# A change to a kernel

A Trainium2 kernel in raw Bass. Each change is traced through the code before it is run; then its result is given, and at the end why.

## The inputs

From the reference program:

~~~python
D_MODEL = 1024
BATCH = 1
SEQ = 1024
DEPTH = 2
DEC_BATCH = 1
DEC_SEQ = 256
PAST_LEN = 128
GRID_W = 64
HD = 64
H_A = 4
Q_LORA = 256
KV_LORA = 128
NOPE_A = 64
ROPE_A = 32
V_A = 64
H_B = 4
DIL_PATTERNS = ((128, 1), (512, 4), (2048, 16))
N_BUCKETS = 32
MAX_DISTANCE = 1024
H_C = 8
KV_C = 2
D_MIX = H_A * V_A + H_B * HD + H_C * HD
IN_SIZES = (Q_LORA, KV_LORA, ROPE_A, H_B * HD, H_B * HD, H_B * HD, H_C * HD, KV_C * HD, KV_C * HD)
N_IN = sum(IN_SIZES)
D_FF = 2816
CONV_W = 3
Q_BLOCK = 128
ROPE_THETA = 10000.0
EPS = 1e-6
kernel_name = 'hybrid_parallel_encoder'
_drawn_inputs = setup_inputs
def setup_inputs(seed: int = 0) -> dict:
    key = jax.random.key(seed)
    ks = jax.random.split(key, 20)
    f32 = jnp.float32
    def nrm(k, shape, scale):
        return jax.random.normal(k, shape, f32) * scale
    def gain(k, shape):
        return 1.0 + 0.05 * jax.random.normal(k, shape, f32)
    return {
        'x_prompt': nrm(ks[0], (BATCH, SEQ, D_MODEL), 1.0),
        'x_sample': nrm(ks[1], (DEC_BATCH, DEC_SEQ, D_MODEL), 1.0),
        'rel_bias': nrm(ks[2], (N_BUCKETS, H_B), 0.5),
        'norm_mix_pre': gain(ks[3], (DEPTH, D_MODEL)),
        'norm_mix_post': gain(ks[4], (DEPTH, D_MODEL)),
        'w_in': nrm(ks[5], (DEPTH, D_MODEL, N_IN), D_MODEL ** -0.5),
        'q_lora_norm': gain(ks[6], (DEPTH, Q_LORA)),
        'w_uq': nrm(ks[7], (DEPTH, Q_LORA, H_A * (NOPE_A + ROPE_A)), Q_LORA ** -0.5),
        'kv_norm': gain(ks[8], (DEPTH, KV_LORA)),
        'w_ukv': nrm(ks[9], (DEPTH, KV_LORA, H_A * (NOPE_A + V_A)), KV_LORA ** -0.5),
        'c_q_norm': gain(ks[10], (DEPTH, HD)),
        'c_k_norm': gain(ks[11], (DEPTH, HD)),
        'w_out': nrm(ks[12], (DEPTH, D_MIX, D_MODEL), D_MIX ** -0.5),
        'norm_ffn_pre': gain(ks[13], (DEPTH, D_MODEL)),
        'norm_ffn_post': gain(ks[14], (DEPTH, D_MODEL)),
        'w_up': nrm(ks[15], (DEPTH, D_MODEL, 2 * D_FF), D_MODEL ** -0.5),
        'conv_w': nrm(ks[16], (DEPTH, CONV_W, 2 * D_FF), CONV_W ** -0.5),
        'conv_b': nrm(ks[17], (DEPTH, 2 * D_FF), 0.01),
        'w_down': nrm(ks[18], (DEPTH, D_FF, D_MODEL), D_FF ** -0.5),
    }
def setup_inputs(seed=0):
    import zlib
    import numpy as np
    out = dict(_drawn_inputs(seed))
    spreads = {}
    factors = {'conv_b': 4.592}
    for name, (base, spread) in spreads.items():
        noise = np.random.default_rng([zlib.crc32(name.encode()), seed]).standard_normal(out[name].shape)
        drawn = base * np.exp(spread * noise) if base else spread * noise
        out[name] = __import__('jax').numpy.asarray(drawn.astype(out[name].dtype))
    for name, factor in factors.items():
        out[name] = (out[name] * factor).astype(out[name].dtype)
    return out
~~~

## The kernel

This version passes the check below. Parts that the changes do not touch are left out, as marked.

~~~python
import math
from contextlib import ExitStack
import numpy as np
import concourse.bass as bass
from concourse import mybir
from concourse.alu_op_type import AluOpType as ALU
F32 = mybir.dt.float32
F32R = mybir.dt.float32r
ACT = mybir.ActivationFunctionType
AX = mybir.AxisListType
P = 128
D = 1024
DEPTH = 2
SEGS = ((0, 1024), (1024, 256))
T = 1280
BLOCKS = ((0, 512), (512, 512), (1024, 256))
KC = D // P
NT = T // P
H_A, H_B, H_C = 4, 4, 8
HEADS = H_A + H_B + H_C
# ... lines 21 to 24 left out
N_DIST = 2048
XO_EARLY = 5
GW = 1920
VL_COLS = 66
LOG_SET = "natural_log_exp_and_others"
ROW_WINDOW = 65
ROW_PITCH = 72
QAN, QAR, KAN, KAR, VA = 0, 256, 384, 640, 672
QB, KB, VB = 928, 1184, 1440
QC, KC_ROW, VC = 1696, 2208, 2336
Z_ROWS = 2464
# ... lines 36 to 46 left out
    c.ident = take("ident", [P, P])
# ... lines 48 to 132 left out
    c.q1 = [take("q1_0", [P, T], F32R), q1_1, q1_2]
    c.q2 = [take("q2_0", [P, T], F32R), q2_1, take("q2_2", [P, T], F32R)]
    c.k1 = [take("k1_0", [P, T], F32R), k1_1]
    c.k2 = [take("k2_0", [P, T], F32R), k2_1]
    c.vh = [take(f"vh{i}", [P, NT, P], F32R) for i in range(2)]
    c.vl = [take(f"vl{i}", [P, NT, VL_COLS], F32R) for i in range(2)]
    at[0] = max(at[0], projections_end)
    c.rq = take("rq", [P, T])
    c.rk = take("rk", [P, T])
    c.vt = take("vt", [P, T])
    c.ph = [take(f"ph{i}", [P, 512], F32R) for i in range(4)]
    c.pl = [take(f"pl{i}", [P, 512], F32R) for i in range(4)]
    c.mx = take("mx", [P, 8, 2])
# ... lines 146 to 158 left out
    c.gl = [nc.alloc_sbuf_tensor_at(f"gl{i}", [P, GW], F32R, offset=h_at + (8 * i + 5) * chunk + 4 * GW) for i in range(2)]
    c.ps = nc.alloc_psum_tensor("ps", [P, 8 * 512], F32)
def bank(c, b, w=512, rows=slice(0, P), off=0):
    return c.ps[rows, b * 512 + off:b * 512 + off + w]
# ... lines 163 to 179 stand in the diff
def unit_psum(c, half, t0=0, t1=T, rows=slice(0, P)):
    return c.ps[rows, half * 1536 + t0:half * 1536 + t1]
GAIN_ROWS = [("norm_mix_pre", 0, 8, G_MIX_PRE), ("norm_mix_post", 8 * DEPTH, 8, G_MIX_POST),
             ("norm_ffn_pre", 16 * DEPTH, 8, G_FFN_PRE), ("norm_ffn_post", 24 * DEPTH, 8, G_FFN_POST),
             ("q_lora_norm", 32 * DEPTH, 2, G_QL), ("kv_norm", 34 * DEPTH, 1, G_KV),
             ("c_q_norm", 35 * DEPTH, 1, G_CQ), ("c_k_norm", 36 * DEPTH, 1, G_CK)]
# ... lines 186 to 191 left out
        def sem(name):
            return ex.enter_context(nc.semaphore(name))
# ... lines 194 to 255 left out
def turn_input(nc, c):
    TB = 5
    with ExitStack() as ex:
        def sem(name):
            return ex.enter_context(nc.semaphore(name))
# ... lines 261 to 264 left out
        with nc.Block() as block:
            @block.sync
            def _(sp):
                for t in range(4, NT):
                    sp.wait_ge(turned, 2 * (t - 3))
                    src = c.x_prompt[0, t * P:(t + 1) * P, :] if t < 8 else c.x_sample[0, (t - 8) * P:(t - 7) * P, :]
# ... lines 271 to 321 left out
        def sem(name):
            return ex.enter_context(nc.semaphore(name))
# ... lines 324 to 360 left out
        def sem(name):
            return ex.enter_context(nc.semaphore(name))
# ... lines 363 to 421 left out
def add_normed(nc, c, L, post_gain, pre_gain=None, next_unit=None):
# ... lines 423 to 428 left out
    with ExitStack() as ex:
        def sem(name):
            return ex.enter_context(nc.semaphore(name))
# ... lines 432 to 441 left out
        with nc.Block() as block:
# ... lines 443 to 593 left out
            def _(pool):
# ... lines 595 to 603 left out
                def low(b):
                    t0, w = BLOCKS[b]
                    for k in range(KC):
                        if k not in LOW_ON_DVE:
                            pool.wait_ge(hi_done, KC * b + k + 1)
                            pool.tensor_tensor(c.hl[:, k, t0:t0 + w], c.xo[k][:, t0:t0 + w], c.hh[:, k, t0:t0 + w].bitcast(F32),
                                               ALU.subtract).then_inc(lo_pool, 1)
# ... lines 611 to 616 left out
                add(2)
                low(1)
                low(2)
        end_phase(nc, [late, summed, logged, root, scaled, added_pool, added_dve, squared, new_summed, new_logged, new_root,
# ... lines 621 to 628 stand in the diff
    return c.w_out[bass.ds(L, 1), :, n * P:n * P + P].rearrange("a (k p) n -> p (a k) n", p=P)
def up_unit(c, L, i, unit):
    col = (i * 2 + unit // 2) * P + (unit % 2) * D_FF
    return c.w_up[bass.ds(L, 1), :, bass.ds(col, P)].rearrange("a (k p) n -> p (a k) n", p=P)
def first_units(pe, c, blocks, unit):
    for b in blocks:
        t0, w = BLOCKS[b]
# ... lines 636 to 638 left out
def load_weights(sp, c, n, dst, src, raw_arrived, w_lo, ready=0):
    if n >= 2 + ready:
        sp.wait_ge(w_lo, n - 1 - ready)
    sp.dma_start(dst, src).then_inc(raw_arrived[n % 2], 16)
def split_hi(act, c, n, raw_arrived, w_used, w_hi, part=lambda t: t[:], arrivals=None, ready=0, done=0):
# ... lines 644 to 648 left out
def split_lo(pool, c, n, w_hi, w_lo, part=lambda t: t[:], ready=0):
    pool.wait_ge(w_hi, n + 1 - ready)
    pool.tensor_tensor(part(c.wl[n % 2]), part(c.raw[n % 2]), part(c.wh[n % 2]).bitcast(F32), ALU.subtract).then_inc(w_lo, 1)
def latent_projections(nc, c, L):
# ... lines 653 to 657 left out
    with ExitStack() as ex:
        def sem(name):
            return ex.enter_context(nc.semaphore(name))
        raw_arrived = [sem("raw_arrived0"), sem("raw_arrived1")]
        w_hi, w_lo, w_used = sem("w_hi"), sem("w_lo"), sem("w_used")
# ... lines 663 to 665 left out
        cos_done, roped = sem("cos_done"), sem("roped")
        stored = [sem(f"stored{i}") for i in range(3)]
        with nc.Block() as block:
            @block.sync
            def _(sp):
# ... lines 671 to 673 left out
                for k in range(2):
                    src = c.w_uq[bass.ds(L, 1), k * P:k * P + P, :].rearrange("a p (h n) -> (a p) h n", h=H_A)
# ... lines 676 to 679 left out
                src = c.w_ukv[bass.ds(L, 1), :, :].rearrange("a p (h n) -> (a p) h n", h=H_A)
# ... lines 681 to 698 left out
            def _(pe):
# ... lines 700 to 724 left out
                for j, (unit, col, chunks, row) in enumerate(outs):
# ... lines 726 to 730 left out
                    pairs = [tuple(wide[unit](t[unit % 2])[:, i * row_len + col:i * row_len + col + P] for t in (c.wh, c.wl)) + (k,)
# ... lines 732 to 805 left out
            def _(dve):
# ... lines 807 to 830 left out
                rope(6, slice(0, 32), 0, 0)
                low_latent(2)
                dve.wait_ge(roped, 1)
                rope(9, slice(0, P), 1, 1)
        end_phase(nc, raw_arrived + [w_hi, w_lo, w_used, tables, unit_done, evacuated, squared, aux_done, aux_read_act,
                                     aux_read_dve, root, normed, lat_hi, lat_lo, cos_done, roped] + stored)
# ... lines 837 to 843 stand in the diff
        raw_arrived = [sem("raw_arrived0"), sem("raw_arrived1")]
        w_hi, w_lo, w_used = sem("w_hi"), sem("w_lo"), sem("w_used")
        tables, evacuated, squared, unit_sum, turned = sem("tables"), sem("evacuated"), sem("squared"), sem("unit_sum"), sem("turned")
        sum_read, turn_read, root, cos_done, added, roped = (sem("sum_read"), sem("turn_read"), sem("root"), sem("cos_done"),
                                                             sem("added"), sem("roped"))
        stored, head0 = [sem(f"stored{i}") for i in range(3)], sem("head0")
        with nc.Block() as block:
            @block.sync
            def _(sp):
                sp.wait_ge(c.latents_stored, 16 * 3)
                for dst, row, n in ((c.rq[0:64, :], QAN, 64), (c.rq[64:96, :], QAR, 32), (c.rk[0:64, :], KAN, 64),
                                    (c.rk[64:96, :], KAR, 32), (c.vt[0:64, :], VA, 64)):
                    sp.dma_start(dst, c.s_z[row:row + n, :]).then_inc(head0, 16)
                sp.dma_start(c.cos[:], c.d_cos_c).then_inc(tables, 16)
                sp.dma_start(c.sin[:], c.d_sin_c).then_inc(tables, 16)
                def store(n):
                    if n in ROPED:
                        sp.wait_ge(roped, n - ROPED[0] + 1)
                    else:
                        sp.wait_ge(evacuated, n + 1)
                    done = stored[n % 3] if n < UNITS - 3 else c.heads_stored
                    sp.dma_start(c.s_z[rows[n]:rows[n] + P, :], c.stage[n % 3][:]).then_inc(done, 16)
                for n in range(2, UNITS):
# ... lines 867 to 877 stand in the diff
                    r = n - ROPED[0]
                    t0, w = BLOCKS[b]
                    pe.wait_ge(evacuated, n + 1)
                    if 3 * r + b >= 1:
                        pe.wait_ge(sum_read, 3 * r + b)
                    pe.matmul(bank(c, 6, w), c.block_ones[:], c.psq[n % 2][:, t0:t0 + w], start=True, stop=True).then_inc(unit_sum, 1)
# ... lines 884 to 889 stand in the diff
                        pe.wait_ge(evacuated, n - 1)
                    if n - 1 in ROPED:
# ... lines 892 to 898 stand in the diff
                def roots(n, blocks):
                    r = n - ROPED[0]
                    for b in blocks:
                        t0, w = BLOCKS[b]
                        x = 3 * r + b
                        act.wait_ge(unit_sum, x + 1)
                        if r >= 1:
                            act.wait_ge(roped, r)
# ... lines 907 to 915 stand in the diff
                    elif n == 0:
                        act.wait_ge(c.latents_stored, 16 * 3)
                    if n in ROPED:
                        if n >= ROPED[2]:
                            act.wait_ge(unit_sum, 3 * (n - ROPED[1]))
                        act.activation(c.psq[n % 2][:], unit_psum(c, n % 2), ACT.Square).then_inc(squared, 1)
                        g = G_CK if rows[n] == KC_ROW else G_CQ
                        act.activation(c.stage[n % 3][:], unit_psum(c, n % 2), ACT.Identity, scale=c.gain[:, g:g + 1]).then_inc(evacuated, 1)
                    else:
                        act.activation(c.stage[n % 3][:], unit_psum(c, n % 2), ACT.Copy, scale=0.125 if n < 2 else 1.0).then_inc(evacuated, 1)
                    if n + 2 < UNITS:
# ... lines 927 to 932 stand in the diff
                for n in range(UNITS):
                    if n + 2 < UNITS:
                        split_lo(pool, c, n + 2, w_hi, w_lo, ready=2)
                    if n in ROPED:
                        pool.wait_ge(evacuated, n + 1)
# ... lines 938 to 945 stand in the diff
                    rot = c.rot[n % 2]
                    for b, (t0, w) in enumerate(BLOCKS):
                        dve.wait_ge(turned, 3 * r + b + 1)
                        dve.tensor_tensor(rot[:, t0:t0 + w], bank(c, 7, w), c.sin[:, t0:t0 + w], ALU.mult).then_inc(turn_read, 1)
                    dve.wait_ge(turn_read, 3 * r + 3)
                    dve.wait_ge(cos_done, r + 1)
                    dve.tensor_tensor(rot[:], rot[:], c.st2[n % 2][:], ALU.add).then_inc(added, 1)
# ... lines 953 to 958 stand in the diff
    STEPS = []
    for half in range(2):
        block = [(2 * half, 512 * half, 512, kt, kt == 0, kt == 7) for kt in range(8)]
        STEPS += block[0:4] + [(1, 1024, 256, 8 + half, half == 0, half == 1)] + block[4:8]
    NS = len(STEPS)
# ... lines 964 to 977 stand in the diff
    G_TOTAL = HEADS * NS
    G_END = G_TOTAL + PV_LAG + 4
    STEP_SCALE = {"A": 96 ** -0.5, "B": 1.0, "C": 0.125}
    def kind(h):
        return "A" if h < 4 else "B" if h < 8 else "C"
    def kv(h):
        return h % 2 if h < 8 else (h - 8) // 4
    def new_kv(h):
        return 0 <= h <= 8 or h == 12
    def kv_count(h):
        return sum(new_kv(i) for i in range(h + 1))
    def max_lead(h):
# ... lines 990 to 1007 stand in the diff
        return [3 * h + LAST.index(i)] if 0 <= h < HEADS and i in LAST else []
    def out_block(o):
        q0, w = STEPS[LAST[o % 3]][1:3]
        r0 = 64 * (o // 3 % 2)
        return q0, w, slice(r0, r0 + 64)
# ... lines 1013 to 1027 stand in the diff
            if what == "max":
                return max_taken, NM * h + j + 1
            if what == "values":
                return v_lo, 2 * (kv_count(h) - 1) + j + 1
            return row_copied, 3 * h + j + 1
        with nc.Block() as block:
            @block.sync
# ... lines 1035 to 1040 stand in the diff
                        sp.dma_start(c.rq[0:64, :], c.s_z[QAN + 64 * h:QAN + 64 * h + 64, :]).then_inc(q_raw, 16)
                        sp.dma_start(c.rq[64:96, :], c.s_z[QAR + 32 * h:QAR + 32 * h + 32, :]).then_inc(q_raw, 16)
                    else:
                        row = QB + 64 * (h - 4) if h < 8 else QC + 64 * (h - 8)
                        for half in range(2):
                            sp.dma_start(c.rq[64 * half:64 * half + 64, :], c.s_z[row:row + 64, :]).then_inc(q_raw, 16)
# ... lines 1047 to 1049 left out
                    sp.wait_ge(k_lo, 3 * n)
                    if kind(h) != "A" and n > 4:
                        sp.wait_ge(k_hi_low, 3 * (n - 4))
                    if kind(h) == "A":
                        sp.dma_start(c.rk[0:64, :], c.s_z[KAN + 64 * h:KAN + 64 * h + 64, :]).then_inc(k_raw, 16)
                        sp.dma_start(c.rk[64:96, :], c.s_z[KAR:KAR + 32, :]).then_inc(k_raw, 16)
# ... lines 1056 to 1060 left out
                    if kind(h) == "B":
                        if h > 4:
                            sp.wait_ge(table_lo, 2 * (h - 4))
                        for i in range(2):
                            src = bass.AP(tensor=c.s_line.tensor, offset=(h - 4) * N_DIST + i * GW // 2,
# ... lines 1066 to 1074 left out
            def _(pe):
                def scores(g):
# ... lines 1077 to 1079 left out
                    q1, q2, k1, k2 = c.q1[h % 3], c.q2[h % 3], c.k1[kv(h)], c.k2[kv(h)]
# ... lines 1081 to 1103 left out
                    for k, (a, b) in enumerate(prods):
                        mm = pe.matmul(out, a, b, start=(k == 0), stop=(k == len(prods) - 1))
# ... lines 1106 to 1119 left out
                def max_scores(h, j, b):
                    qt, k0, w, kb = MAXES[j]
# ... lines 1122 to 1133 left out
                    mm = pe.matmul(out, c.q1[h % 3][0:r, qt * P:qt * P + P], keys, start=True, stop=kind(h) != "B")
                    if kind(h) == "B":
                        x0 = 1024 + qt * P - k0 - w
                        mm = pe.matmul(out, c.ident_r[:], c.gh[h % 2][:, x0:x0 + w], start=False, stop=True)
                    mm.then_inc(max_scored, 1)
                def turn_values(h, part, b):
                    if h >= 1:
                        pe.wait_ge(v_raw, 16 * (kv_count(h) - 1))
                    for t in (range(8) if part == 0 else range(8, 10)):
                        mm = pe.transpose(bank(c, b, 64, off=(t % 8) * 64), c.vt[0:64, t * P:t * P + P], c.ident[0:64, 0:64])
                    mm.then_inc(v_turned, 1)
                def turn_row(h, r, b):
                    if r == 1:
# ... lines 1147 to 1160 stand in the diff
                        if n >= 2:
                            pe.wait_ge(*side_read(side_order[n - 2]))
                        what, h, j = item
                        if what == "max":
                            max_scores(h, j, side_bank[item])
                        elif what == "values":
                            turn_values(h, j, side_bank[item])
                        else:
                            turn_row(h, j, side_bank[item])
                        n += 1
                    if g >= PV_LAG:
                        values(g - PV_LAG)
# ... lines 1173 to 1183 stand in the diff
                        act.wait_ge(k_raw, 32 * (kv_count(h) - 1))
                    if h == 1 and b == 0:
                        act.wait_ge(c.heads_stored, 16 * 3)
                    if h >= 2:
                        act.wait_ge(scored, NS * (h - 1))
                    if kind(h) == "A":
                        act.activation(c.k1[kv(h)][0:96, t0:t0 + w], c.rk[0:96, t0:t0 + w], ACT.Copy).then_inc(k_hi, 1)
                    else:
                        act.activation(c.k1[kv(h)][:, t0:t0 + w], c.rk[:, t0:t0 + w], ACT.Copy).then_inc(k_hi, 1)
                        if kind(h) == "B":
                            act.activation(c.k2[kv(h)][0:64, t0:t0 + w], c.rk[0:64, t0:t0 + w], ACT.Copy).then_inc(k_hi_low, 1)
                def split_table(h, i):
                    act.wait_ge(table_raw, 32 * (h - 3))
                    act.activation(c.gh[h % 2][:, i * GW // 2:(i + 1) * GW // 2], c.graw[i][:], ACT.Copy).then_inc(table_hi, 1)
                def copy_row(h, r, b):
                    act.wait_ge(row_turned, 3 * h + r + 1)
                    t0, t1 = (x * P for x in ROW_TILES[r])
                    row = c.q1[h % 3][96:97, t0:t1] if kind(h) == "A" else c.q2[h % 3][64:65, t0:t1]
                    act.activation(row, bank(c, b, t1 - t0, slice(0, 1)), ACT.Copy).then_inc(row_copied, 1)
                def denominators(o):
                    q0, w, rows = out_block(o)
                    act.wait_ge(pv_done, o // 3 * NS + LAST[o % 3] + 1)
                    if o >= 1:
                        act.wait_ge(scaled, o)
# ... lines 1208 to 1214 stand in the diff
                        scores = bank(c, ST + g % 3, w)
                        act.wait_ge(scored, g + 1)
                        if g >= RING:
# ... lines 1218 to 1225 stand in the diff
                        split_table(h + 1, i - 3)
                    for what, head, j in side_work(h, i):
                        if what == "row":
                            copy_row(head, j, side_bank[what, head, j])
                    for o in ended(g, PV_LAG + 1):
                        denominators(o)
            @block.gpsimd
            def _(pool):
                before = [None, None, 0]
                def settle(rows, semaphore, count):
# ... lines 1236 to 1250 stand in the diff
                    pool.tensor_tensor(c.q2[h % 3][0:r, t0:t0 + w], c.rq[0:r, t0:t0 + w], c.q1[h % 3][0:r, t0:t0 + w].bitcast(F32),
                                       ALU.subtract).then_inc(q_lo, 1)
                def lo_k(h, b):
                    t0, w = BLOCKS[b]
                    n = 3 * (kv_count(h) - 1) + b + 1
                    if kind(h) == "C":
                        pool.wait_ge(k_raw, 32 * (kv_count(h) - 1))
                        pool.wait_ge(scored, NS * (h - 1))
                        settle((0, 64), k_hi_low, n - 12)
                        pool.tensor_copy(c.k2[kv(h)][0:64, t0:t0 + w], c.rk[0:64, t0:t0 + w]).then_inc(k_hi_low, 1)
                    pool.wait_ge(k_hi, n)
# ... lines 1262 to 1268 left out
                def lo_table(h, i):
                    sl = slice(i * GW // 2, (i + 1) * GW // 2)
                    n = 2 * (h - 4) + i + 1
                    pool.wait_ge(table_hi, n)
                    settle((0, P), table_lo, n)
                    pool.tensor_tensor(c.gl[h % 2][:, sl], c.graw[i][:], c.gh[h % 2][:, sl].bitcast(F32), ALU.subtract).then_inc(table_lo, 1)
                def split_output(o):
# ... lines 1276 to 1280 left out
                    pool.tensor_tensor(c.hl[rows, o // 6, q0:q0 + w], c.ot[o % 2][rows, 0:w], c.hh[rows, o // 6, q0:q0 + w].bitcast(F32),
                                       ALU.subtract).then_inc(out_lo, 1)
                def stationary_constants(slot):
                    if slot == 1:
                        pool.wait_ge(c.heads_stored, 16 * 3)
                    settle((96, 97), consts, 3 * slot + 1)
                    pool.memset(c.k1[slot][96:97, :].bitcast(F32), 1.0).then_inc(consts, 1)
# ... lines 1288 to 1303 stand in the diff
            def _(dve):
                def take_max(h, j, b):
                    qt, k0, w, kb = MAXES[j]
                    if h >= 1 and j == 0:
                        dve.wait_ge(max_ready, 2 * h)
                    if h >= 1 and j == 8:
                        dve.wait_ge(row_turned, 3 * h - 1)
                    dve.wait_ge(max_scored, NM * h + j + 1)
                    if qt < 8:
                        dve.tensor_reduce(c.mx[:, qt, kb:kb + 1], bank(c, b, w), AX.X, ALU.max).then_inc(max_taken, 1)
                    else:
                        m0 = max_column(qt)
                        dve.tensor_reduce(c.m[:, m0:m0 + 1], bank(c, b, w), AX.X, ALU.max, negate=True).then_inc(max_taken, 1)
                    if j in (7, 17):
# ... lines 1318 to 1321 left out
                        m0 = max_column(4 * r)
                        dve.tensor_reduce(c.m[:, m0:m0 + 4], c.mx[:, 4 * r:4 * r + 4, :], AX.X, ALU.max, negate=True).then_inc(max_ready, 1)
                def split_values(h, part, b):
                    n = kv_count(h) - 1
                    tiles, nt = (slice(0, 8), 8) if part == 0 else (slice(8, 10), 2)
                    src = bank(c, b, 64 * nt).rearrange("p (t v) -> p t v", v=64)
                    dve.wait_ge(v_turned, 2 * n + part + 1)
                    if h >= 2:
                        dve.wait_ge(pv_done, NS * (h - 1))
                    dve.tensor_copy(c.vh[kv(h)][:, tiles, 0:64], src).then_inc(v_hi, 1)
                    dve.wait_ge(v_hi, 2 * n + part + 1)
                    dve.tensor_tensor(c.vl[kv(h)][:, tiles, 0:64], src, c.vh[kv(h)][:, tiles, 0:64].bitcast(F32), ALU.subtract).then_inc(v_lo, 1)
                def scale_output(o):
                    q0, w, rows = out_block(o)
                    dve.wait_ge(rden_done, o + 1)
                    if o >= 2:
# ... lines 1338 to 1346 stand in the diff
                        dve.memset(c.k2[kv(h + 1)][64:65, :].bitcast(F32), 1.0).then_inc(consts, 1)
                    for what, head, j in side_work(*divmod(g + 1, NS)):
                        if what == "max":
                            take_max(head, j, side_bank[what, head, j])
                        elif what == "values":
                            split_values(head, j, side_bank[what, head, j])
                    if 0 <= g < G_TOTAL:
                        w = STEPS[i][2]
                        dve.wait_ge(exp_done, 2 * g + 2)
                        if g >= RING:
                            dve.wait_ge(pv_done, g - RING + 1)
                        dve.tensor_tensor(c.pl[g % RING][:, 0:w], bank(c, ST + g % 3, w), c.ph[g % RING][:, 0:w].bitcast(F32),
                                          ALU.subtract).then_inc(p_low, 1)
# ... lines 1360 to 1364 left out
def project_and_normalise(nc, c, L):
    ADD_ON_DVE = (2, 4, 6)
    OUT_BANKS = (1, 2, 4, 5)
# ... lines 1368 to 1373 left out
    def x_chunk(b, k):
# ... lines 1375 to 1378 left out
        half = slice(256 * (k % 2), 256 * (k % 2) + 256)
        return c.mx_ring[4][:, half] if k < 2 else c.my[0][:, 4 + (k - 2) // 2, half]
    with ExitStack() as ex:
        def sem(name):
            return ex.enter_context(nc.semaphore(name))
# ... lines 1384 to 1400 left out
        with nc.Block() as block:
            @block.sync
            def _(sp):
# ... lines 1404 to 1409 left out
                def store(b):
                    t0, w = BLOCKS[b]
                    for k in range(KC):
                        wait_added(sp, b, k)
                        sp.dma_start(c.s_x[:, k, t0:t0 + w], y_chunk(b, k)).then_inc(stored, 16)
# ... lines 1415 to 1504 left out
            def _(act):
# ... lines 1506 to 1512 left out
                def evacuate(n, b):
                    x = KC * b + n
                    w = BLOCKS[b][1]
                    src = bank(c, OUT_BANKS[x % 4], w)
# ... lines 1517 to 1731 left out
def gated_mlp(nc, c, L):
# ... lines 1733 to 1736 left out
    with ExitStack() as ex:
        def sem(name):
            return ex.enter_context(nc.semaphore(name))
        raw_arrived = [sem("raw_arrived0"), sem("raw_arrived1")]
        w_hi, w_lo, w_used = sem("w_hi"), sem("w_lo"), sem("w_used")
# ... lines 1742 to 1745 left out
        with nc.Block() as block:
# ... lines 1747 to 1849 left out
            def _(act):
# ... lines 1851 to 1878 left out
                with act.Fori(1, FF_PAIRS) as i:
                    n = first(i)
                    half = 2 + 3 * (i - 1)
# ... lines 1882 to 1933 left out
            def _(dve):
                def shift(i, unit, units=1):
# ... lines 1936 to 1943 left out
                    for seg, (t0, s) in enumerate(SEGS):
                        mm = dve.scalar_tensor_tensor(out=c.cb[unit][:, t0:t0 + s - 1], in0=unit_psum(c, unit % 2, t0 + 1, t0 + s),
# ... lines 1946 to 1980 left out
                for u in range(24):
                    o, (t0, w) = u // 3, BLOCKS[u % 3]
                    if u == 23:
                        dve.wait_ge(w_used, first(FF_PAIRS))
# ... lines 1985 to 1989 left out
def encoder(nc, c):
    c.s_x = nc.dram_tensor("residual", (P, KC, T), F32, kind="Internal").ap()
    c.s_z = nc.dram_tensor("heads", (Z_ROWS, T), F32, kind="Internal").ap()
    c.s_line = nc.dram_tensor("distance_lines", (H_B, N_DIST), F32, kind="Internal").ap()
# ... lines 1994 to 2002 stand in the diff
        attention(nc, c, L)
        project_and_normalise(nc, c, L)
        gated_mlp(nc, c, L)
        add_normed(nc, c, L, G_FFN_POST)
# ... lines 2007 to 2019 left out
def distance_constants():
    dist = 1023 - np.arange(N_DIST)
    half, exact = 16, 8
# ... lines 2023 to 2047 left out
def kernel(**inputs):
# ... lines 2049 to 2053 left out
    def declare(name, a):
        a = np.ascontiguousarray(a)
        arrays[name] = a
        return nc.dram_tensor(name, a.shape, mybir.dt.from_np(a.dtype), kind="ExternalInput").ap()
# ... lines 2058 to 2070 left out
~~~

## The check

Each version is built for the chip and then run in the instruction-level simulator with its race detector on. The run must end, and the outputs must be finite and agree with the reference within bounds. A version can fail by a data race, a semaphore race, a deadlock, NaN or inf, wrong values, a read of memory that it has not written, or a refusal by the build. The simulator fills memory that was never written with NaN and refuses most reads of bytes that still belong to an earlier tile.

## Change 1, to the kernel above

~~~diff
--- before.py
+++ after.py
@@ -163,17 +163,19 @@
 def end_phase(nc, sems):
     nums = [s.num for s in sems]
     nc.multi_engine_barrier(list(nc.engines), sems_to_clear=range(min(nums), max(nums) + 1))
-def product(pe, out, pairs):
+def product(pe, out, pairs, after_chunk=None):
     for k, (wh, wl, xh, xl) in enumerate(pairs):
         pe.matmul(out, wh, xh, start=(k == 0), stop=False)
         pe.matmul(out, wh, xl, start=False, stop=False)
         last = pe.matmul(out, wl, xh, start=False, stop=(k == len(pairs) - 1))
+        if after_chunk and k < len(pairs) - 1:
+            after_chunk(k)
     return last
-def project(pe, c, slot, half, after_block=None):
+def project(pe, c, slot, half, after_block=None, after_chunk=None):
     for b, (t0, w) in enumerate(BLOCKS):
         last = product(pe, bank(c, 3 * half + b, w),
                        [(c.wh[slot][:, k, :], c.wl[slot][:, k, :], c.hh[:, k, t0:t0 + w], c.hl[:, k, t0:t0 + w])
-                        for k in range(KC)])
+                        for k in range(KC)], (lambda k: after_chunk(b, k)) if after_chunk else None)
         if after_block and b < 2:
             after_block(b)
     return last
@@ -621,8 +623,15 @@
                        normed, hi_done, lo_pool, lo_dve, stored, raw_arrived, w_hi, w_lo, unit_done])
 def w_in_chunk(c, L, col):
     return c.w_in[bass.ds(L, 1), :, col:col + P].rearrange("a (k p) n -> p (a k) n", p=P)
-HEAD_UNITS = [(QB, 416), (QB + P, 544), (KB, 672), (KB + P, 800), (VB, 928), (QC, 1184), (QC + P, 1312), (QC + 2 * P, 1440),
-              (QC + 3 * P, 1568), (KC_ROW, 1696), (VC, 1824), (VB + P, 1056)]
+HEAD_UNITS = [(QB, 416), (QB + P, 544), (QC, 1184), (QC + P, 1312), (QC + 2 * P, 1440), (QC + 3 * P, 1568), (KC_ROW, 1696),
+              (KB, 672), (KB + P, 800), (VB, 928), (VC, 1824), (VB + P, 1056)]
+MAXES = [(qt, 512 * kb, 512, kb) for qt in range(8) for kb in range(2)]
+MAXES[8:8] = [(8, 1024, 256, 2), (9, 1024, 256, 2)]
+NM = len(MAXES)
+ROW_TILES = ((0, 4), (8, 10), (4, 8))
+def max_column(qt):
+    r = 1 if qt >= 8 else 2 * (qt // 4)
+    return r * ROW_PITCH + qt - ROW_TILES[r][0]
 def head_unit(c, L, n):
     return w_in_chunk(c, L, HEAD_UNITS[n][1])
 def out_unit(c, L, n):
@@ -837,7 +846,8 @@
 def head_projections(nc, c, L):
     UNITS = 12
     rows = [row for row, _ in HEAD_UNITS]
-    ROPED = range(5, 10)
+    ROPED = range(2, 7)
+    FIRST_SIDE, TURN_VALUES, TURN_ROWS = 9, 10, 11
     with ExitStack() as ex:
         def sem(name):
             return ex.enter_context(nc.semaphore(name))
@@ -867,11 +877,21 @@
                     load_weights(sp, c, n, c.raw[n % 2][:], head_unit(c, L, n), raw_arrived, w_lo, 2)
                     if n >= 4:
                         store(n - 4)
-                for n in range(UNITS - 4, UNITS):
+                sp.wait_ge(c.q_hi, 3)
+                sp.wait_ge(c.q_lo, 3)
+                sp.dma_start(c.rq[0:64, :], c.s_z[QAN + 64:QAN + 128, :]).then_inc(c.q_raw, 16)
+                sp.dma_start(c.rq[64:96, :], c.s_z[QAR + 32:QAR + 64, :]).then_inc(c.q_raw, 16)
+                for n in range(UNITS - 4, UNITS - 2):
+                    store(n)
+                sp.wait_ge(c.k_lo, 3)
+                sp.dma_start(c.rk[0:64, :], c.s_z[KAN + 64:KAN + 128, :]).then_inc(c.k_raw, 16)
+                sp.dma_start(c.rk[64:96, :], c.s_z[KAR:KAR + 32, :]).then_inc(c.k_raw, 16)
+                sp.wait_ge(c.v_turned, 2)
+                sp.dma_start(c.vt[0:64, :], c.s_z[VA + 64:VA + 128, :]).then_inc(c.v_raw, 16)
+                for n in range(UNITS - 2, UNITS):
                     store(n)
                 for i in range(3):
                     sp.wait_ge(stored[i], 16 * 3)
-                sp.wait_ge(head0, 16 * 5)
             @block.tensor
             def _(pe):
                 def norm_and_turn(n, b):
@@ -884,6 +904,44 @@
                     if 3 * r + b >= 1:
                         pe.wait_ge(turn_read, 3 * r + b)
                     pe.matmul(bank(c, 7, w), c.perm_c[:], c.stage[n % 3][:, t0:t0 + w], start=True, stop=True).then_inc(turned, 1)
+                def first_maximum(j):
+                    qt, k0, w, kb = MAXES[j]
+                    if j == 0:
+                        pe.wait_ge(sum_read, 3 * len(ROPED))
+                        pe.wait_ge(turn_read, 3 * len(ROPED))
+                    pe.wait_ge(c.q_hi, qt // 4 + 1)
+                    pe.wait_ge(c.k_hi, kb + 1)
+                    if j >= 2:
+                        pe.wait_ge(c.max_taken, j - 1)
+                    pe.matmul(bank(c, 6 + j % 2, w), c.q1[0][0:96, qt * P:qt * P + P], c.k1[0][0:96, k0:k0 + w],
+                              start=True, stop=True).then_inc(c.max_scored, 1)
+                def first_values(part):
+                    pe.wait_ge(head0, 16 * 5)
+                    pe.wait_ge(c.max_taken, NM - 1 + part)
+                    for t in (range(8) if part == 0 else range(8, 10)):
+                        mm = pe.transpose(bank(c, 6 + part, 64, off=(t % 8) * 64), c.vt[0:64, t * P:t * P + P], c.ident[0:64, 0:64])
+                    mm.then_inc(c.v_turned, 1)
+                def first_row(r):
+                    pe.wait_ge(c.m_padded, 1)
+                    pe.wait_ge(c.max_ready, 2)
+                    if r < 2:
+                        pe.wait_ge(c.v_lo, r + 1)
+                    else:
+                        pe.wait_ge(c.row_copied, 1)
+                    for k, qt in enumerate(range(*ROW_TILES[r])):
+                        m0 = max_column(qt)
+                        mm = pe.transpose(bank(c, 6 + r % 2, P, slice(0, ROW_WINDOW), off=k * P), c.m[:, m0:m0 + ROW_WINDOW], c.ident[:])
+                    mm.then_inc(c.row_turned, 1)
+                def side(n, b, k):
+                    x = KC * b + k
+                    if n == FIRST_SIDE and x >= 6 and x % 2 == 0:
+                        first_maximum((x - 6) // 2)
+                    elif n == TURN_VALUES and x < 18 and x % 2 == 0:
+                        first_maximum(9 + x // 2)
+                    elif n == TURN_VALUES and x in (20, 22):
+                        first_values((x - 20) // 2)
+                    elif n == TURN_ROWS and x in (4, 7, 10):
+                        first_row((x - 4) // 3)
                 for n in range(UNITS):
                     if n >= 2:
                         pe.wait_ge(w_lo, n - 1)
@@ -892,7 +950,7 @@
                         project(pe, c, n % 2, n % 2, lambda b: norm_and_turn(n - 1, b)).then_inc(w_used, 1)
                         norm_and_turn(n - 1, 2)
                     else:
-                        project(pe, c, n % 2, n % 2).then_inc(w_used, 1)
+                        project(pe, c, n % 2, n % 2, after_chunk=(lambda b, k: side(n, b, k)) if n >= FIRST_SIDE else None).then_inc(w_used, 1)
             @block.scalar
             def _(act):
                 act.preload_act_table_set(LOG_SET)
@@ -907,9 +965,23 @@
                         act.activation(c.pln[:, t0:t0 + w], bank(c, 6, w), ACT.Ln, scale=1.0 / 64, bias=c.eps[:]).then_inc(sum_read, 1)
                         act.wait_ge(sum_read, x + 1)
                         act.activation(c.pr[:, t0:t0 + w], c.pln[:, t0:t0 + w], ACT.Exp, scale=-0.5).then_inc(root, 1)
+                def first_high(b):
+                    t0, w = BLOCKS[b]
+                    if b == 0:
+                        act.wait_ge(head0, 16 * 5)
+                        act.wait_ge(roped, len(ROPED))
+                    act.activation(c.q1[0][0:96, t0:t0 + w], c.rq[0:96, t0:t0 + w], ACT.Copy).then_inc(c.q_hi, 1)
+                    act.activation(c.k1[0][0:96, t0:t0 + w], c.rk[0:96, t0:t0 + w], ACT.Copy).then_inc(c.k_hi, 1)
+                def first_row(r):
+                    act.wait_ge(c.row_turned, r + 1)
+                    t0, t1 = (x * P for x in ROW_TILES[r])
+                    act.activation(c.q1[0][96:97, t0:t1], bank(c, 6 + r % 2, t1 - t0, slice(0, 1)), ACT.Copy).then_inc(c.row_copied, 1)
                 for n in range(UNITS):
                     if n - 1 in ROPED:
                         roots(n - 1, (0, 1))
+                    if n == TURN_ROWS:
+                        for r in range(3):
+                            first_row(r)
                     act.wait_ge(w_used, n + 1)
                     if n >= 3:
                         act.wait_ge(stored[n % 3], 16 * (n // 3))
@@ -927,6 +999,9 @@
                         split_hi(act, c, n + 2, raw_arrived, w_used, w_hi, ready=2)
                     if n - 1 in ROPED:
                         roots(n - 1, (2,))
+                    if n == FIRST_SIDE - 1:
+                        for b in range(3):
+                            first_high(b)
             @block.gpsimd
             def _(pool):
                 pool.wait_ge(tables, 32)
@@ -938,8 +1013,42 @@
                         if n >= ROPED[2]:
                             pool.wait_ge(roped, n - ROPED[1])
                         pool.tensor_tensor(c.st2[n % 2][:], c.stage[n % 3][:], c.cos[:], ALU.mult).then_inc(cos_done, 1)
+                for b, (t0, w) in enumerate(BLOCKS):
+                    pool.wait_ge(c.q_hi, b + 1)
+                    pool.tensor_tensor(c.q2[0][0:96, t0:t0 + w], c.rq[0:96, t0:t0 + w], c.q1[0][0:96, t0:t0 + w].bitcast(F32),
+                                       ALU.subtract).then_inc(c.q_lo, 1)
+                for b, (t0, w) in enumerate(BLOCKS):
+                    pool.wait_ge(c.k_hi, b + 1)
+                    pool.tensor_tensor(c.k2[0][0:96, t0:t0 + w], c.rk[0:96, t0:t0 + w], c.k1[0][0:96, t0:t0 + w].bitcast(F32),
+                                       ALU.subtract).then_inc(c.k_lo, 1)
+                pool.wait_ge(c.k_lo, 3)
+                pool.memset(c.k1[0][96:97, :].bitcast(F32), 1.0).then_inc(c.consts, 1)
+                pool.wait_ge(c.consts, 1)
+                pool.memset(c.vh[0][:, :, 64:P].bitcast(F32), 1.0).then_inc(c.consts, 1)
+                pool.memset(c.vl[0][:, :, 64:VL_COLS].bitcast(F32), 0.0).then_inc(c.consts, 1)
             @block.vector
             def _(dve):
+                def first_maximum(j):
+                    qt, k0, w, kb = MAXES[j]
+                    dve.wait_ge(c.max_scored, j + 1)
+                    if qt < 8:
+                        dve.tensor_reduce(c.mx[:, qt, kb:kb + 1], bank(c, 6 + j % 2, w), AX.X, ALU.max).then_inc(c.max_taken, 1)
+                    else:
+                        m0 = max_column(qt)
+                        dve.tensor_reduce(c.m[:, m0:m0 + 1], bank(c, 6 + j % 2, w), AX.X, ALU.max, negate=True).then_inc(c.max_taken, 1)
+                    if j in (7, 17):
+                        r = j // 16
+                        dve.wait_ge(c.max_taken, j + 1)
+                        m0 = max_column(4 * r)
+                        dve.tensor_reduce(c.m[:, m0:m0 + 4], c.mx[:, 4 * r:4 * r + 4, :], AX.X, ALU.max, negate=True).then_inc(c.max_ready, 1)
+                def first_values(part):
+                    tiles, nt = (slice(0, 8), 8) if part == 0 else (slice(8, 10), 2)
+                    src = bank(c, 6 + part, 64 * nt).rearrange("p (t v) -> p t v", v=64)
+                    dve.wait_ge(c.v_turned, part + 1)
+                    dve.tensor_copy(c.vh[0][:, tiles, 0:64], src).then_inc(c.v_hi, 1)
+                    dve.wait_ge(c.v_hi, part + 1)
+                    dve.tensor_tensor(c.vl[0][:, tiles, 0:64], src, c.vh[0][:, tiles, 0:64].bitcast(F32), ALU.subtract).then_inc(c.v_lo, 1)
+                dve.memset(c.m[:], 0.0).then_inc(c.m_padded, 1)
                 dve.wait_ge(tables, 32)
                 for n in ROPED:
                     r = n - ROPED[0]
@@ -953,6 +1062,11 @@
                     dve.wait_ge(added, r + 1)
                     dve.wait_ge(root, 3 * r + 3)
                     dve.tensor_tensor(c.stage[n % 3][:], rot[:], c.pr[:], ALU.mult).then_inc(roped, 1)
+                dve.wait_ge(c.m_padded, 1)
+                for j in range(NM):
+                    first_maximum(j)
+                for part in range(2):
+                    first_values(part)
         end_phase(nc, raw_arrived + [w_hi, w_lo, w_used, tables, evacuated, squared, unit_sum, turned, sum_read, turn_read,
                                      root, cos_done, added, roped, head0] + stored)
 def attention(nc, c, L):
@@ -964,14 +1078,7 @@
     FIRST = [i for i, step in enumerate(STEPS) if step[4]]
     LAST = [8, 13, 17]
     assert all(STEPS[i][0] == block and STEPS[i][5] for block, i in enumerate(LAST))
-    MAXES = [(qt, 512 * kb, 512, kb) for qt in range(8) for kb in range(2)]
-    MAXES[8:8] = [(8, 1024, 256, 2), (9, 1024, 256, 2)]
-    NM = len(MAXES)
     assert NM == NS
-    ROW_TILES = ((0, 4), (8, 10), (4, 8))
-    def max_column(qt):
-        r = 1 if qt >= 8 else 2 * (qt // 4)
-        return r * ROW_PITCH + qt - ROW_TILES[r][0]
     SIDE, ST, OB = 0, 2, 5
     RING = 4
     PV_LAG = 3
@@ -990,18 +1097,18 @@
         return 13 if h < 4 or h == 8 else 12 if h < 8 else 14
     def side_work(h, i):
         work = []
-        if 0 <= h < HEADS and i < NM - max_lead(h):
+        if 0 < h < HEADS and i < NM - max_lead(h):
             work.append(("max", h, max_lead(h) + i))
-        if 0 <= h + 1 < HEADS and i >= NS - max_lead(h + 1):
+        if 0 < h + 1 < HEADS and i >= NS - max_lead(h + 1):
             work.append(("max", h + 1, i - (NS - max_lead(h + 1))))
-        if i in (3, 11) and new_kv(h + 1):
+        if i in (3, 11) and h >= 0 and new_kv(h + 1):
             work.append(("values", h + 1, (i - 3) // 8))
-        if i == 7 and 0 <= h < HEADS:
+        if i == 7 and 0 < h < HEADS:
             work.append(("row", h, 2))
-        if i in (15, 17) and 0 <= h + 1 < HEADS:
+        if i in (15, 17) and 0 < h + 1 < HEADS:
             work.append(("row", h + 1, (i - 15) // 2))
         return work
-    side_order = [item for g in range(-2 * NS, G_TOTAL) for item in side_work(*divmod(g, NS))]
+    side_order = [item for g in range(G_TOTAL) for item in side_work(*divmod(g, NS))]
     side_bank = {item: SIDE + n % 2 for n, item in enumerate(side_order)}
     def ended(g, lag):
         h, i = divmod(g - lag, NS)
@@ -1013,15 +1120,12 @@
     with ExitStack() as ex:
         def sem(name):
             return ex.enter_context(nc.semaphore(name))
-        q_raw, k_raw, v_raw, table_raw = sem("q_raw"), sem("k_raw"), sem("v_raw"), sem("table_raw")
-        consts, q_hi, k_hi, k_hi_low, q_lo, k_lo = (sem("consts"), sem("q_hi"), sem("k_hi"), sem("k_hi_low"), sem("q_lo"),
-                                                    sem("k_lo"))
-        table_hi, table_lo, v_turned, v_hi, v_lo = (sem("table_hi"), sem("table_lo"), sem("v_turned"), sem("v_hi"),
-                                                    sem("v_lo"))
-        max_scored, max_taken, max_ready, row_turned, row_copied = (sem("max_scored"), sem("max_taken"), sem("max_ready"),
-                                                                    sem("row_turned"), sem("row_copied"))
+        q_raw, k_raw, v_raw, consts, q_hi, k_hi, q_lo, k_lo = c.q_raw, c.k_raw, c.v_raw, c.consts, c.q_hi, c.k_hi, c.q_lo, c.k_lo
+        v_turned, v_hi, v_lo, max_scored, max_taken, max_ready = c.v_turned, c.v_hi, c.v_lo, c.max_scored, c.max_taken, c.max_ready
+        row_turned, row_copied, m_padded = c.row_turned, c.row_copied, c.m_padded
+        table_raw, k_hi_low, table_hi, table_lo = sem("table_raw"), sem("k_hi_low"), sem("table_hi"), sem("table_lo")
         weights = sem("weights")
-        scored, exp_done, p_low, pv_done, m_padded = sem("scored"), sem("exp_done"), sem("p_low"), sem("pv_done"), sem("m_padded")
+        scored, exp_done, p_low, pv_done = sem("scored"), sem("exp_done"), sem("p_low"), sem("pv_done")
         ln_done, rden_done, scaled, out_hi, out_lo = sem("ln_done"), sem("rden_done"), sem("scaled"), sem("out_hi"), sem("out_lo")
         def side_read(item):
             what, h, j = item
@@ -1035,6 +1139,8 @@
             def _(sp):
                 sp.wait_ge(c.heads_stored, 16 * 3)
                 for h in range(1, HEADS):
+                    if h == 1:
+                        continue
                     sp.wait_ge(q_hi, 3 * h)
                     sp.wait_ge(q_lo, 3 * h)
                     if kind(h) == "A":
@@ -1147,14 +1253,12 @@
                         pe.wait_ge(max_taken, NM * h + 10)
                     else:
                         pe.wait_ge(max_ready, 2 * h + r // 2 + 1)
-                    if h == 0:
-                        pe.wait_ge(m_padded, 1)
                     for k, qt in enumerate(range(*ROW_TILES[r])):
                         m0 = max_column(qt)
                         mm = pe.transpose(bank(c, b, P, slice(0, ROW_WINDOW), off=k * P), c.m[:, m0:m0 + ROW_WINDOW], c.ident[:])
                     mm.then_inc(row_turned, 1)
                 n = 0
-                for g in range(-2 * NS, G_TOTAL + PV_LAG):
+                for g in range(G_TOTAL + PV_LAG):
                     if 0 <= g < G_TOTAL:
                         scores(g)
                     for item in side_work(*divmod(g, NS)):
@@ -1173,11 +1277,6 @@
             @block.scalar
             def _(act):
                 act.preload_act_table_set(LOG_SET)
-                def split_q(h, b):
-                    t0, w = BLOCKS[b]
-                    if h >= 1:
-                        act.wait_ge(q_raw, 32 * h)
-                    act.activation(c.q1[h % 3][0:96, t0:t0 + w], c.rq[0:96, t0:t0 + w], ACT.Copy).then_inc(q_hi, 1)
                 def split_k(h, b):
                     t0, w = BLOCKS[b]
                     if h >= 1:
@@ -1208,7 +1307,7 @@
                     act.activation(c.ln_den[0:64, 0:w], bank(c, OB + o % 3, w, slice(64, P)), ACT.Ln).then_inc(ln_done, 1)
                     act.wait_ge(ln_done, o + 1)
                     act.activation(c.rden[0:64, 0:w], c.ln_den[0:64, 0:w], ACT.Exp, scale=-1.0).then_inc(rden_done, 1)
-                for g in range(-2 * NS, G_END):
+                for g in range(G_END):
                     h, i = divmod(g, NS)
                     if 0 <= g < G_TOTAL:
                         w = STEPS[i][2]
@@ -1218,8 +1317,6 @@
                             act.wait_ge(pv_done, g - RING + 1)
                         act.activation(c.ph[g % RING][:, 0:w], scores, ACT.Exp, scale=STEP_SCALE[kind(h)]).then_inc(exp_done, 1)
                         act.activation(scores, scores, ACT.Exp, scale=STEP_SCALE[kind(h)]).then_inc(exp_done, 1)
-                    if i in (9, 11, 13) and h + 2 < 2:
-                        split_q(h + 2, (i - 9) // 2)
                     if i < 3 and new_kv(h + 1):
                         split_k(h + 1, i)
                     if i in (3, 4) and kind(h + 1) == "B":
@@ -1236,15 +1333,16 @@
                     if before[0] is not None and before[0] != rows:
                         pool.wait_ge(before[1], before[2])
                     before[:] = [rows, semaphore, count]
-                def split_q(h, b):
+                def high_q(h, b):
                     t0, w = BLOCKS[b]
-                    if h >= 2:
-                        pool.wait_ge(q_raw, 32 * h)
-                        if h >= 3:
-                            pool.wait_ge(scored, NS * (h - 2))
-                        r = 96 if kind(h) == "A" else P
-                        settle((0, r), q_hi, 3 * h + b + 1)
-                        pool.tensor_copy(c.q1[h % 3][0:r, t0:t0 + w], c.rq[0:r, t0:t0 + w]).then_inc(q_hi, 1)
+                    pool.wait_ge(q_raw, 32 * h)
+                    if h >= 3:
+                        pool.wait_ge(scored, NS * (h - 2))
+                    r = 96 if kind(h) == "A" else P
+                    settle((0, r), q_hi, 3 * h + b + 1)
+                    pool.tensor_copy(c.q1[h % 3][0:r, t0:t0 + w], c.rq[0:r, t0:t0 + w]).then_inc(q_hi, 1)
+                def low_q(h, b):
+                    t0, w = BLOCKS[b]
                     r = 96 if kind(h) == "A" else 64
                     pool.wait_ge(q_hi, 3 * h + b + 1)
                     settle((0, r), q_lo, 3 * h + b + 1)
@@ -1288,16 +1386,20 @@
                     settle((0, P), consts, 3 * slot + 3)
                     pool.memset(c.vh[slot][:, :, 64:P].bitcast(F32), 1.0).then_inc(consts, 1)
                     pool.memset(c.vl[slot][:, :, 64:VL_COLS].bitcast(F32), 0.0).then_inc(consts, 1)
-                for g in range(-2 * NS, G_END):
+                for b in range(3):
+                    high_q(1, b)
+                stationary_constants(1)
+                for g in range(G_END):
                     h, i = divmod(g, NS)
+                    if h == 0 and i in (3, 4, 5):
+                        low_q(1, i - 3)
                     if i in (9, 11, 13) and h + 2 < HEADS:
-                        split_q(h + 2, (i - 9) // 2)
+                        high_q(h + 2, (i - 9) // 2)
+                        low_q(h + 2, (i - 9) // 2)
                     if i < 3 and new_kv(h + 1):
                         lo_k(h + 1, i)
                     if i in (4, 5) and kind(h + 1) == "B":
                         lo_table(h + 1, i - 4)
-                    if h == -1 and i in (4, 5):
-                        stationary_constants(i - 4)
                     for o in ended(g, PV_LAG + 3):
                         split_output(o)
             @block.vector
@@ -1338,9 +1440,7 @@
                         dve.wait_ge(out_lo, o - 1)
                     dve.tensor_tensor(c.ot[o % 2][rows, 0:w], bank(c, OB + o % 3, w, slice(0, 64)), c.rden[0:64, 0:w],
                                       ALU.mult).then_inc(scaled, 1)
-                dve.memset(c.m[:], 0.0).then_inc(m_padded, 1)
-                dve.wait_ge(m_padded, 1)
-                for g in range(-2 * NS, G_END):
+                for g in range(G_END):
                     h, i = divmod(g, NS)
                     if i == 1 and h + 1 in (4, 5):
                         dve.wait_ge(scored, NS * h)
@@ -1994,9 +2094,26 @@
     place_buffers(nc, c)
     c.latents_stored = nc.alloc_semaphore("latents_stored")
     c.heads_stored = nc.alloc_semaphore("heads_stored")
+    c.q_raw = nc.alloc_semaphore("q_raw")
+    c.k_raw = nc.alloc_semaphore("k_raw")
+    c.v_raw = nc.alloc_semaphore("v_raw")
+    c.consts = nc.alloc_semaphore("consts")
+    c.q_hi = nc.alloc_semaphore("q_hi")
+    c.k_hi = nc.alloc_semaphore("k_hi")
+    c.q_lo = nc.alloc_semaphore("q_lo")
+    c.k_lo = nc.alloc_semaphore("k_lo")
+    c.v_turned = nc.alloc_semaphore("v_turned")
+    c.v_hi = nc.alloc_semaphore("v_hi")
+    c.v_lo = nc.alloc_semaphore("v_lo")
+    c.max_scored = nc.alloc_semaphore("max_scored")
+    c.max_taken = nc.alloc_semaphore("max_taken")
+    c.max_ready = nc.alloc_semaphore("max_ready")
+    c.row_turned = nc.alloc_semaphore("row_turned")
+    c.row_copied = nc.alloc_semaphore("row_copied")
+    c.m_padded = nc.alloc_semaphore("m_padded")
     load_constants(nc, c)
     turn_input(nc, c)
-    with nc.Fori(0, DEPTH) as L:
+    for L in range(DEPTH):
         split_normed(nc, c, L, G_MIX_PRE, lambda i: w_in_chunk(c, L, P * i))
         latent_projections(nc, c, L)
         head_projections(nc, c, L)
~~~

### Trace

1. Hunks in the diff's order.
 - `product` and `project` gain `after_chunk`, called only under `k < len(pairs) - 1`.
 - `HEAD_UNITS` is reordered; `MAXES`, `NM`, `ROW_TILES`, `max_column` move to module level.
 - `head_projections`: `ROPED` becomes 2..6, and units 9, 10, 11 are named for side work.
 - SP: loads head 1's `c.rq`, `c.rk`, `c.vt` on `c.q_raw`, `c.k_raw`, `c.v_raw`.
 - PE: `first_maximum`, `first_values`, `first_row` in banks 6 and 7, dispatched by `side`.
 - ACT: `first_high` (`c.q1[0]`, `c.k1[0]`), and three `first_row` calls at unit 11.
 - Pool: low parts of q and k, and constants of slot 0. DVE: maxima, values, the memset of `c.m`.
 - `attention`: head 0's side work goes, loops start at g = 0, semaphores come from `c`, and `split_q` becomes `high_q`/`low_q`.
 - `encoder`: 17 allocated semaphores, and `for L in range(DEPTH)`.

2. `HEAD_UNITS`. Roped entries must be the four QC units and KC_ROW. New indices: 0 QB, 1 QB+P, 2..5 QC, 6 KC_ROW, 7 KB, 8 KB+P, 9 VB, 10 VC, 11 VB+P. `range(2, 7)` covers 2..6, five units. The 0.125 scale for `n < 2` still falls on QB. Each row keeps its w_in column (KB 672, VC 1824). These are consistent.

3. Banks 6 and 7 before the side work. Does `first_maximum(0)` overwrite a norm sum? It waits `sum_read` and `turn_read` at 15. The roped units give 5 x 3 = 15 increments each, the last from unit 6, whose `norm_and_turn` is issued in unit 7. The projection uses banks 0..2 and 3..5. Both waits are on PE's own queue, so j = 1 in bank 7 is covered too.

4. Unit 9 by hand. Does PE wait on something that waits on PE? The first side call is at x = 6, needing `q_hi >= 1` and `k_hi >= 1`. ACT gives them at the end of its n = 8 trip, after `w_used >= 9`, which is unit 8's product and precedes unit 9. `first_high` also needs `roped >= 5` and `head0 >= 80`, neither of which needs unit 9. No cycle there.

5. Which x values reach `side`? `x = KC * b + k` with KC = 8. `product` calls the hook when `k < len(pairs) - 1`, and `project` builds 8 pairs, so k runs 0..6. The reachable x are 0..6, 8..14 and 16..22. The values 7, 15 and 23 never occur.

6. Unit 9 takes even x from 6: 6, 8, 10, 12, 14, 16, 18, 20, 22, so j = 0..8. Unit 10 takes even x below 18: 0, 2, ..., 16, so j = 9..17. That makes 18 maxima = NM. x = 20 and 22 give `first_values(0)` and `(1)`. None of these is a missing value. `MAXES` has (8,...) and (9,...) at j = 8, 9; DVE reduces mx at j = 7 and j = 17, giving `max_ready` = 2. `first_values(part)` waits `max_taken` at 17 and 18, which frees banks 6 and 7 in turn.

7. Unit 11: `elif n == TURN_ROWS and x in (4, 7, 10): first_row((x - 4) // 3)`. x = 4 is b = 0, k = 4: r = 0. x = 7 is b = 0, k = 7: r = 1. x = 10 is b = 1, k = 2: r = 2. By step 5 the hook is not called for k = 7. Is there another path to x = 7? b = 0 with k = 7 is the only decomposition, and `after_block` is not passed for n >= FIRST_SIDE. So `first_row(1)` is never issued on PE.

8. Counts on `c.row_turned`. PE issues r = 0 after `v_lo >= 1`, giving 1. ACT's `first_row(0)` waits `row_turned >= 1`, copies bank 6 and gives `row_copied` 1. PE's r = 2 waits only `m_padded`, `max_ready >= 2` and `row_copied >= 1`, all met, writes bank 6 and raises `row_turned` to 2. No other line in this phase increments it.

9. ACT at unit 11 runs `for r in range(3): first_row(r)`. r = 1 waits `row_turned >= 2`, met by the r = 2 transposes; it then copies row 0 of bank 7, left from the values and maximum 17, into `q1[0][96:97, 1024:1280]`. Those bytes are written, so this is finite but wrong. r = 2 waits `row_turned >= 3`, and the count stops at 2.

10. Could a later PE instruction supply the third increment? The next ones are in `attention`'s `turn_row`, after this phase's `end_phase` barrier. ACT is in that barrier and cannot reach it. ACT also never evacuates unit 11, so SP's `store(11)` waits `evacuated >= 12` for ever. The wait is therefore permanent.

11. The wrong read in step 9, as a race. DVE reads bank 7 in `first_values(1)`. ACT's read of bank 7 follows `row_turned >= 2`, and PE asked only for `v_lo >= 1`, since the r = 1 wait on `v_lo >= 2` is gone with the call. Two engines reading one bank × quadrant at once collide, as the Trainium skill's PSUM page says, reads included. In time, DVE's two short operations follow x = 22 of unit 10, while ACT's read comes after x = 10 of unit 11, a dozen chunks of three matmuls later. Overlap is unlikely; whether the detector objects to unordered reads is not shown.

12. Remaining places. `side_work(0, i)` gives max 1, j = 0..12, for i = 5..17, and head 1 continues with 13..17; `values` at 3 and 11 remain. Pool's `high_q(1)` waits `q_raw >= 32`, which the SP loads supply. SP reloads `c.rq` after `q_hi >= 3` and `q_lo >= 3`, both readers done. `c.rk` waits `k_lo >= 3`, which follows `k_hi`. Whether `q1[0]` or `vh[0]` overlaps projection buffers lies in left-out lines; `act.wait_ge(roped, len(ROPED))` guards the roped temporaries. Attention's clearing list is left out as well.

13. Weighing. The missing r = 1 transposes are certain on every schedule, and ACT stops at `row_turned >= 3` in the first layer, before any output exists. The unordered bank 7 read is only possible. The forecast is a hang in `head_projections`, unit 11.

Verdict before the run: it deadlocks (chance of passing: 3 in 100).

### Result

The version failed with a data race.

~~~text
PsumBankConflict: PSUM bank conflict (core 0): Activation READ(ps) and the earlier DVE READ(ps) both use PSUM bank 7, partitions 0-31, and nothing orders them: the earlier instruction is DVE instruction #145 and engine Activation is only synchronized with DVE instructions through #143.
Prior Instruction I-2886 : DVE TensorTensor wait:S[v_hi]>=2 out=[dt.float32r@vl0_141_set+528:[[660, 128], [66, 2], [1, 64]]] in=[dt.float32@ps_set+3584:[[4096, 128], [1, 128]], dt.float32@vh0_139_set+1024:[[1280, 128], [128, 2], [1, 64]]] op=AluOpType.subtract  update:S[v_lo]++1
Current Instruction I-2715 : ACT Activation wait:S[row_turned]>=2 out=[dt.float32r@q1_0_134_set+123904:[[1280, 1], [1, 256]]] in=[dt.float32@ps_set+3584:[[4096, 1], [1, 256]], 0, 1, 0] func=ActivationFunctionType.Copy  update:S[row_copied]++1
~~~

## Trying a fix

Step 7 finds it: x = 7 never reaches `side`, so row 1 is not transposed. The message is step 11's race: ACT's row 1 copy (I-2715, `row_turned` >= 2) and DVE #145 (I-2886, `v_lo`) share bank 7; ordering stops at #143. Three reachable x values restore it.

~~~diff
--- before.py
+++ after.py
@@ -941,6 +941,6 @@
                     elif n == TURN_VALUES and x in (20, 22):
                         first_values((x - 20) // 2)
-                    elif n == TURN_ROWS and x in (4, 7, 10):
-                        first_row((x - 4) // 3)
+                    elif n == TURN_ROWS and x in (4, 8, 12):
+                        first_row((x - 4) // 4)
                 for n in range(UNITS):
                     if n >= 2:
~~~

The values 4, 8 and 12 have k = 4, 0 and 4, so rows 0, 1 and 2 are all issued in order. Row 1 now waits for `v_lo` >= 2 before `row_turned` reaches 2, which orders ACT behind DVE #145, and the third increment ends ACT's last wait. Row 2 needs only `row_copied` >= 1, with no cycle. The remaining risk is a buffer overlap or a semaphore clear in left-out lines, hidden until now; it weighs less than the printed counts, which agree. Chance of passing: 80 in 100.

The patched version passed the check.

The run confirms that the reads of bank 7 are ordered and that the three row waits end; the patched version was not run on a chip. This is a cure, and it gives up nothing of the change: the side work stays in units 9 to 11, with the three row turns in unit 11. "Row 2 needs only `row_copied` >= 1" is inexact: `first_row` also waits for `m_padded` and `max_ready`, both already met. The other printed branches of `side` use reachable values.

## Why change 1 failed

Two engines that use one PSUM bank and quadrant need an order between them, reads included; the message and the Trainium skill's PSUM page both give this rule. A call that is never made also takes its waits with it. Before the change, `pe.wait_ge(*side_read(side_order[n - 2]))` made each side item from the third on wait for the last reader of its bank.

A chip would be harmed: ACT's next wait, `row_turned >= 3`, has no source (not run). Whether the two reads would overlap in time is not shown.

The trace in hindsight. Step 13 went wrong. Step 11 had named the very pair of reads, but the trace called that race "only possible", arguing from time: "a dozen chunks of three matmuls later". It also left open "whether the detector objects to unordered reads".

The check fails a version for a data race, and the rule includes reads against reads. Elapsed time is not order. ACT's unordered r = 1 read stands before its r = 2 wait in `for r in range(3)`, so the conflict is met before ACT can block. Both faults were certain, and program order on ACT ranks the conflict first.

The hang in steps 9 and 10 follows from the code, but no run shows it. The patched version has neither fault: `row_turned` reaches 3, and bank 7 is transposed only after `v_lo >= 2`.

To carry over. When side work is dispatched by a computed index, list the index values the hook can really produce, and for each skipped call list the waits that vanish with it. Judge every access that loses its ordering by semaphores rather than elapsed time. If the skipped call also starves a later wait on the engine that makes the unordered access, rank the two faults by which comes first on that engine.
